# Input-projection weights: paired high/low tiles, and a DRAM scratch copy of the split weights reused by later token groups

A Trainium2 kernel in Tile, reviewed for correctness before it was run.

## The reference

~~~python
import math
import jax, jax.numpy as jnp
from jax import lax
import numpy as np
D_MODEL = 1024
BATCH = 1
SEQ = 2048
DEPTH = 1
DEC_BATCH = 8
DEC_SEQ = 16
PAST_LEN = 512
CHUNK = 64
D_MIX = 2 * D_MODEL
HEAD_DIM = 64
D_A = 3 * D_MIX // 8
H_A = D_A // HEAD_DIM
R_W = 64
R_A = 64
GN_EPS = 64e-5
D_B = 3 * D_MIX // 8
H_B = D_B // HEAD_DIM
N_GROUPS = 2
HPG = H_B // N_GROUPS
D_STATE = 128
CONV_W = 4
CONV_DIM = D_B + 2 * N_GROUPS * D_STATE
D_C = D_MIX - D_A - D_B
H_C = D_C // HEAD_DIM
SB_BLOCK = 128
W_SHIFT = 3 * D_A + R_W + R_A
O1 = W_SHIFT
O2 = O1 + D_A
O3 = O2 + D_B
O4 = O3 + CONV_DIM
O5 = O4 + H_B
O6 = O5 + D_C
O7 = O6 + D_C
O8 = O7 + D_C
N_IN = O8 + D_C
IN_SPLITS = (O1, O2, O3, O4, O5, O6, O7, O8)
kernel_name = 'hybrid_rwkv7_mamba2_stickbreaking_stream_step'
def rms_norm(x, w, eps=1e-6):
    xf = x.astype(jnp.float32)
    y = xf * lax.rsqrt(jnp.mean(xf * xf, axis=-1, keepdims=True) + eps)
    return (y * w.astype(jnp.float32)).astype(x.dtype)
def token_shift(u, prev, mu):
    u_prev = jnp.concatenate([prev.astype(u.dtype), u[:, :-1]], axis=1)
    return u + (u_prev - u) * mu, u[:, -1:]
def rwkv7_branch(ua, gate, S0, shift0, p):
    B, T, _ = ua.shape
    f32 = jnp.float32
    us, new_shift = token_shift(ua, shift0, p['rwkv_mu'])
    r, k, v, w_lo, a_lo = jnp.split(us, [D_A, 2 * D_A, 3 * D_A, 3 * D_A + R_W], axis=-1)
    w_log = -jax.nn.softplus(-(p['rwkv_w0'] + jnp.tanh(w_lo) @ p['rwkv_w2']).astype(f32)) - 0.5
    decay = jnp.exp(-jnp.exp(w_log))
    a = jax.nn.sigmoid((p['rwkv_a0'] + a_lo @ p['rwkv_a2']).astype(f32))
    heads = lambda t: t.astype(f32).reshape(B, T, H_A, HEAD_DIM)
    r, k, v, decay, a = heads(r), heads(k), heads(v), heads(decay), heads(a)
    kk = k * p['rwkv_k_k'].astype(f32).reshape(H_A, HEAD_DIM)
    kk = kk / jnp.maximum(jnp.sqrt(jnp.sum(kk * kk, axis=-1, keepdims=True)), 1e-12)
    k = k * (1.0 + (a - 1.0) * p['rwkv_k_a'].astype(f32).reshape(H_A, HEAD_DIM))
    def step(S, inp):
        r_t, w_t, k_t, v_t, rm_t, ad_t = inp
        sa = jnp.einsum('bhij,bhj->bhi', S, rm_t)
        S = S * w_t[:, :, None, :] + sa[..., None] * ad_t[:, :, None, :] + v_t[..., None] * k_t[:, :, None, :]
        return S, jnp.einsum('bhij,bhj->bhi', S, r_t)
    seq = tuple(t.swapaxes(0, 1) for t in (r, decay, k, v, -kk, kk * a))
    S_T, y = lax.scan(step, S0.astype(f32), seq)
    y = y.swapaxes(0, 1)
    mean = jnp.mean(y, axis=-1, keepdims=True)
    var = jnp.mean(jnp.square(y - mean), axis=-1, keepdims=True)
    y = (y - mean) * lax.rsqrt(var + GN_EPS) * p['rwkv_ln_w'].astype(f32).reshape(H_A, HEAD_DIM) \
        + p['rwkv_ln_b'].astype(f32).reshape(H_A, HEAD_DIM)
    y = y + jnp.sum(r * k * p['rwkv_r_k'].astype(f32), axis=-1, keepdims=True) * v
    out = y.reshape(B, T, D_A) * jax.nn.silu(gate.astype(f32))
    return out.astype(ua.dtype), S_T.astype(S0.dtype), new_shift.astype(shift0.dtype)
def ssd_chunked(x, dt, A, Bm, Cm, S0):
    Bsz, T = x.shape[:2]
    Q = math.gcd(T, CHUNK)
    nC = T // Q
    ch = lambda t: t.reshape(Bsz, nC, Q, *t.shape[2:])
    x, dt, Bm, Cm = ch(x), ch(dt), ch(Bm), ch(Cm)
    xdt = x * dt[..., None]
    a_cs = jnp.cumsum(dt * A, axis=2).transpose(0, 1, 3, 4, 2)
    tril = jnp.tril(jnp.ones((Q, Q), dtype=bool))
    seg = jnp.exp(jnp.where(tril, a_cs[..., :, None] - a_cs[..., None, :], -jnp.inf))
    scores = jnp.einsum('bcqgn,bcsgn->bcgqs', Cm, Bm)[:, :, :, None] * seg
    y_diag = jnp.einsum('bcgmqs,bcsgmp->bcqgmp', scores, xdt)
    decay_to_end = jnp.exp(a_cs[..., -1:] - a_cs)
    chunk_states = jnp.einsum('bcsgn,bcgms,bcsgmp->bcgmpn', Bm, decay_to_end, xdt)
    chunk_decay = jnp.exp(a_cs[..., -1])
    def step(S, inp):
        st, dec = inp
        return S * dec[..., None, None] + st, S
    S_T, S_in = lax.scan(step, S0, (chunk_states.swapaxes(0, 1), chunk_decay.swapaxes(0, 1)))
    S_in = S_in.swapaxes(0, 1)
    y_off = jnp.einsum('bcqgn,bcgmpn,bcgmq->bcqgmp', Cm, S_in, jnp.exp(a_cs))
    return (y_diag + y_off).reshape(Bsz, T, *x.shape[3:]), S_T
def mamba2_branch(z, xbc, dt_raw, S0, conv0, p):
    B, T, _ = xbc.shape
    f32 = jnp.float32
    xpad = jnp.concatenate([conv0.astype(xbc.dtype), xbc], axis=1)
    new_conv = xpad[:, T:]
    cw = p['ssm_conv_w'].astype(f32)
    conv = sum((xpad[:, i:i + T].astype(f32) * cw[i] for i in range(CONV_W)), start=p['ssm_conv_b'].astype(f32))
    xbc = jax.nn.silu(conv)
    xs, Bm, Cm = jnp.split(xbc, [D_B, D_B + N_GROUPS * D_STATE], axis=-1)
    xs = xs.reshape(B, T, N_GROUPS, HPG, HEAD_DIM)
    Bm = Bm.reshape(B, T, N_GROUPS, D_STATE)
    Cm = Cm.reshape(B, T, N_GROUPS, D_STATE)
    dt = jax.nn.softplus(dt_raw.astype(f32) + p['ssm_dt_bias'].astype(f32)).reshape(B, T, N_GROUPS, HPG)
    A = -jnp.exp(p['ssm_A_log'].astype(f32)).reshape(N_GROUPS, HPG)
    S0g = S0.astype(f32).reshape(B, N_GROUPS, HPG, HEAD_DIM, D_STATE)
    y, S_T = ssd_chunked(xs, dt, A, Bm, Cm, S0g)
    y = y + p['ssm_D'].astype(f32).reshape(N_GROUPS, HPG, 1) * xs
    y = y.reshape(B, T, D_B) * jax.nn.silu(z.astype(f32))
    y = rms_norm(y.reshape(B, T, N_GROUPS, D_B // N_GROUPS),
                 p['ssm_norm_w'].reshape(N_GROUPS, D_B // N_GROUPS), 1e-5).reshape(B, T, D_B)
    return y.astype(z.dtype), S_T.reshape(B, H_B, HEAD_DIM, D_STATE).astype(S0.dtype), new_conv.astype(conv0.dtype)
def stick_breaking_block(q, k, v, q_start):
    f32 = jnp.float32
    z = jnp.einsum('bhqd,bhkd->bhqk', q.astype(f32), k.astype(f32)) * (HEAD_DIM ** -0.5)
    q_pos = q_start + jnp.arange(q.shape[2])
    k_pos = jnp.arange(k.shape[2])
    causal = k_pos[None, :] < q_pos[:, None]
    log_keep = jnp.where(causal, jax.nn.log_sigmoid(-z), 0.0)
    log_tail = lax.cumsum(log_keep, axis=3, reverse=True) - log_keep
    att = jnp.where(causal, jnp.exp(jax.nn.log_sigmoid(z) + log_tail), 0.0)
    return jnp.einsum('bhqk,bhkd->bhqd', att, v.astype(f32))
def stick_breaking_branch(q, k, v, gate, k_cache, v_cache, p):
    B, T, _ = q.shape
    heads = lambda t: t.reshape(B, T, H_C, HEAD_DIM).transpose(0, 2, 1, 3)
    q = rms_norm(heads(q), p['sb_q_norm_w'])
    k = rms_norm(heads(k), p['sb_k_norm_w'])
    v = heads(v)
    P = k_cache.shape[2]
    k_all = jnp.concatenate([k_cache.astype(k.dtype), k], axis=2)
    v_all = jnp.concatenate([v_cache.astype(v.dtype), v], axis=2)
    outs = []
    for start in range(0, T, SB_BLOCK):
        end = min(T, start + SB_BLOCK)
        outs.append(stick_breaking_block(q[:, :, start:end], k_all[:, :, :P + end], v_all[:, :, :P + end], P + start))
    o = jnp.concatenate(outs, axis=2).transpose(0, 2, 1, 3).reshape(B, T, D_C)
    o = o * jax.nn.silu(gate.astype(jnp.float32))
    return o.astype(gate.dtype), k, v
def hybrid_layer(x, p, S_rwkv, shift, S_ssm, conv_buf, k_cache, v_cache):
    h = rms_norm(x, p['norm_w'])
    u = h @ p['w_in']
    ua, ga, zb, xbc, dtb, qc, kc, vc, gc = jnp.split(u, IN_SPLITS, axis=-1)
    oa, S_rwkv, shift = rwkv7_branch(ua, ga, S_rwkv, shift, p)
    ob, S_ssm, conv_buf = mamba2_branch(zb, xbc, dtb, S_ssm, conv_buf, p)
    oc, k_new, v_new = stick_breaking_branch(qc, kc, vc, gc, k_cache, v_cache, p)
    y = x + (jnp.concatenate([oa, ob, oc], axis=-1) @ p['w_out']).astype(x.dtype)
    return y, (S_rwkv, shift, S_ssm, conv_buf, k_new, v_new)
def setup_inputs(seed: int = 0) -> dict:
    key = jax.random.key(seed)
    ks = iter(jax.random.split(key, 40))
    f32 = jnp.float32
    nrm = lambda shape, s: s * jax.random.normal(next(ks), shape, f32)
    uni = lambda shape, lo, hi: jax.random.uniform(next(ks), shape, f32, minval=lo, maxval=hi)
    x_prompt = nrm((BATCH, SEQ, D_MODEL), 1.0)
    x_sample = nrm((DEC_BATCH, DEC_SEQ, D_MODEL), 1.0)
    state_rwkv = nrm((DEPTH, DEC_BATCH, H_A, HEAD_DIM, HEAD_DIM), 0.5)
    state_rwkv_shift = nrm((DEPTH, DEC_BATCH, 1, W_SHIFT), 1.0)
    state_ssm = nrm((DEPTH, DEC_BATCH, H_B, HEAD_DIM, D_STATE), 0.1)
    state_conv = nrm((DEPTH, DEC_BATCH, CONV_W - 1, CONV_DIM), 1.0)
    cache_sb_k = nrm((DEPTH, DEC_BATCH, H_C, PAST_LEN, HEAD_DIM), 1.0)
    cache_sb_v = nrm((DEPTH, DEC_BATCH, H_C, PAST_LEN, HEAD_DIM), 1.0)
    norm_w = 1.0 + nrm((DEPTH, D_MODEL), 0.02)
    w_in = nrm((DEPTH, D_MODEL, N_IN), D_MODEL ** -0.5)
    w_out = nrm((DEPTH, D_MIX, D_MODEL), 0.5 * D_MIX ** -0.5)
    rwkv_mu = uni((DEPTH, W_SHIFT), 0.0, 1.0)
    rwkv_w0 = uni((DEPTH, D_A), -4.0, 1.0)
    rwkv_w2 = nrm((DEPTH, R_W, D_A), 0.5 * R_W ** -0.5)
    rwkv_a0 = nrm((DEPTH, D_A), 0.5)
    rwkv_a2 = nrm((DEPTH, R_A, D_A), 0.5 * R_A ** -0.5)
    rwkv_k_k = 0.85 + nrm((DEPTH, D_A), 0.02)
    rwkv_k_a = 1.0 + nrm((DEPTH, D_A), 0.02)
    rwkv_r_k = nrm((DEPTH, H_A, HEAD_DIM), 0.1)
    rwkv_ln_w = 1.0 + nrm((DEPTH, D_A), 0.02)
    rwkv_ln_b = nrm((DEPTH, D_A), 0.02)
    ssm_conv_w = nrm((DEPTH, CONV_W, CONV_DIM), CONV_W ** -0.5)
    ssm_conv_b = nrm((DEPTH, CONV_DIM), 0.02)
    dt0 = jnp.exp(uni((DEPTH, H_B), math.log(1e-3), math.log(1e-1)))
    ssm_dt_bias = dt0 + jnp.log(-jnp.expm1(-dt0))
    ssm_A_log = jnp.log(uni((DEPTH, H_B), 1.0, 16.0))
    ssm_D = 1.0 + nrm((DEPTH, H_B), 0.1)
    ssm_norm_w = 1.0 + nrm((DEPTH, D_B), 0.02)
    sb_q_norm_w = 1.0 + nrm((DEPTH, HEAD_DIM), 0.02)
    sb_k_norm_w = 1.0 + nrm((DEPTH, HEAD_DIM), 0.02)
    return {'x_prompt': x_prompt, 'x_sample': x_sample,
            'state_rwkv': state_rwkv, 'state_rwkv_shift': state_rwkv_shift,
            'state_ssm': state_ssm, 'state_conv': state_conv,
            'cache_sb_k': cache_sb_k, 'cache_sb_v': cache_sb_v,
            'norm_w': norm_w, 'w_in': w_in, 'w_out': w_out,
            'rwkv_mu': rwkv_mu, 'rwkv_w0': rwkv_w0, 'rwkv_w2': rwkv_w2, 'rwkv_a0': rwkv_a0, 'rwkv_a2': rwkv_a2,
            'rwkv_k_k': rwkv_k_k, 'rwkv_k_a': rwkv_k_a, 'rwkv_r_k': rwkv_r_k,
            'rwkv_ln_w': rwkv_ln_w, 'rwkv_ln_b': rwkv_ln_b,
            'ssm_conv_w': ssm_conv_w, 'ssm_conv_b': ssm_conv_b, 'ssm_dt_bias': ssm_dt_bias,
            'ssm_A_log': ssm_A_log, 'ssm_D': ssm_D, 'ssm_norm_w': ssm_norm_w,
            'sb_q_norm_w': sb_q_norm_w, 'sb_k_norm_w': sb_k_norm_w}
def reference(x_prompt, x_sample, state_rwkv, state_rwkv_shift, state_ssm, state_conv, cache_sb_k, cache_sb_v,
              norm_w, w_in, w_out, rwkv_mu, rwkv_w0, rwkv_w2, rwkv_a0, rwkv_a2, rwkv_k_k, rwkv_k_a, rwkv_r_k,
              rwkv_ln_w, rwkv_ln_b, ssm_conv_w, ssm_conv_b, ssm_dt_bias, ssm_A_log, ssm_D, ssm_norm_w,
              sb_q_norm_w, sb_k_norm_w):
    bp, dtp = x_prompt.shape[0], x_prompt.dtype
    zero_rwkv = jnp.zeros((bp, H_A, HEAD_DIM, HEAD_DIM), dtp)
    zero_shift = jnp.zeros((bp, 1, W_SHIFT), dtp)
    zero_ssm = jnp.zeros((bp, H_B, HEAD_DIM, D_STATE), dtp)
    zero_conv = jnp.zeros((bp, CONV_W - 1, CONV_DIM), dtp)
    empty_kv = jnp.zeros((bp, H_C, 0, HEAD_DIM), dtp)
    yp, ys = x_prompt, x_sample
    new_p = [[] for _ in range(6)]
    new_s = [[] for _ in range(6)]
    for l in range(DEPTH):
        p = {'norm_w': norm_w[l], 'w_in': w_in[l], 'w_out': w_out[l],
             'rwkv_mu': rwkv_mu[l], 'rwkv_w0': rwkv_w0[l], 'rwkv_w2': rwkv_w2[l], 'rwkv_a0': rwkv_a0[l],
             'rwkv_a2': rwkv_a2[l], 'rwkv_k_k': rwkv_k_k[l], 'rwkv_k_a': rwkv_k_a[l], 'rwkv_r_k': rwkv_r_k[l],
             'rwkv_ln_w': rwkv_ln_w[l], 'rwkv_ln_b': rwkv_ln_b[l],
             'ssm_conv_w': ssm_conv_w[l], 'ssm_conv_b': ssm_conv_b[l], 'ssm_dt_bias': ssm_dt_bias[l],
             'ssm_A_log': ssm_A_log[l], 'ssm_D': ssm_D[l], 'ssm_norm_w': ssm_norm_w[l],
             'sb_q_norm_w': sb_q_norm_w[l], 'sb_k_norm_w': sb_k_norm_w[l]}
        yp, st_p = hybrid_layer(yp, p, zero_rwkv, zero_shift, zero_ssm, zero_conv, empty_kv, empty_kv)
        ys, st_s = hybrid_layer(ys, p, state_rwkv[l], state_rwkv_shift[l], state_ssm[l], state_conv[l],
                                cache_sb_k[l], cache_sb_v[l])
        for i in range(6):
            new_p[i].append(st_p[i])
            new_s[i].append(st_s[i])
    p_rwkv, p_shift, p_ssm, p_conv, p_k, p_v = [jnp.stack(t) for t in new_p]
    s_rwkv, s_shift, s_ssm, s_conv, s_k, s_v = [jnp.stack(t) for t in new_s]
    return (yp, ys, p_rwkv, p_shift, p_ssm, p_conv, p_k, p_v, s_rwkv, s_shift, s_ssm, s_conv, s_k, s_v)
_first_inputs = setup_inputs
def setup_inputs(seed=0):
    import zlib
    import numpy as np
    out = dict(_first_inputs(seed))
    spreads = {}
    factors = {}
    for name, (base, spread) in spreads.items():
        noise = np.random.default_rng([zlib.crc32(name.encode()), seed]).standard_normal(out[name].shape)
        drawn = base * np.exp(spread * noise) if base else spread * noise
        out[name] = __import__('jax').numpy.asarray(drawn.astype(out[name].dtype))
    for name, factor in factors.items():
        out[name] = (out[name] * factor).astype(out[name].dtype)
    return out
_narrow_inputs = setup_inputs
def setup_inputs(seed=0):
    out = dict(_narrow_inputs(seed))
    wider = {'cache_sb_k': 4.49,
     'rwkv_k_k': 6.5,
     'rwkv_k_a': 3.03,
     'rwkv_ln_w': 12.0,
     'rwkv_ln_b': 12.0,
     'ssm_D': 3.52,
     'ssm_norm_w': 11.08,
     'sb_q_norm_w': 12.0,
     'sb_k_norm_w': 3.03}
    for name, times in wider.items():
        mean = out[name].mean()
        out[name] = (mean + times * (out[name] - mean)).astype(out[name].dtype)
    return out
_drawn_inputs = setup_inputs
def setup_inputs(seed=0):
    import zlib
    import numpy as np
    out = dict(_drawn_inputs(seed))
    spreads = {}
    factors = {'sb_q_norm_w': 4.145}
    for name, (base, spread) in spreads.items():
        noise = np.random.default_rng([zlib.crc32(name.encode()), seed]).standard_normal(out[name].shape)
        drawn = base * np.exp(spread * noise) if base else spread * noise
        out[name] = __import__('jax').numpy.asarray(drawn.astype(out[name].dtype))
    for name, factor in factors.items():
        out[name] = (out[name] * factor).astype(out[name].dtype)
    return out
~~~

## The kernel before

This version passed the check below.

Parts that the change does not touch are left out, as marked.

~~~python
import math
from contextlib import ExitStack, contextmanager
import concourse.bass as bass
import concourse.tile as tile
from concourse import mybir
F32 = mybir.dt.float32
F32R = mybir.dt.float32r
BF16 = mybir.dt.bfloat16
I32 = mybir.dt.int32
AF = mybir.ActivationFunctionType
ALU = mybir.AluOpType
AX = mybir.AxisListType
PSUM = bass.MemoryType.PSUM
DRAM = bass.MemoryType.DRAM
D = 1024
SEQ = 2048
NS = 8
LS = 16
PAST = 512
NTOK = SEQ + NS * LS
WSH = 2432
C_R, C_K, C_V, C_LO, C_G = 0, 768, 1536, 2304, 2432
C_Z, C_X, C_DT = 3200, 3968, 5248
C_Q, C_SK, C_SV, C_SG = 5260, 5772, 6284, 6796
KAPPA = math.exp(-0.5)
NEG = -1.0e30
V_MU, V_W0, V_A0, V_KK, V_KA, V_RK, V_LNW, V_LNB = 0, 19, 25, 31, 37, 43, 49, 55
V_CW, V_CB, V_NW, V_SNW, V_QW, V_N = 61, 101, 111, 119, 125, 126
# ... lines 29 to 36 left out
class Group:
    def __init__(self, p0, np_, sample, pieces, units):
        self.p0, self.np, self.s = p0, np_, sample
        self.n = np_ + (NS * LS if sample else 0)
        self.nt = self.n // 128
        self.tiles = [(128 * i, p0 + 128 * i if 128 * i < np_ else None) for i in range(self.nt)]
        cut = lambda sizes: [Unit(self, sum(sizes[:i]), m) for i, m in enumerate(sizes)]
        self.pieces, self.units = cut(pieces), cut(units)
        self.pn = max(pieces)
    def tok(self, c):
        return self.p0 + c if c < self.np else SEQ + c - self.np
    def segs(self, c0, n):
        r = []
        if c0 < self.np:
            r.append((c0, min(n, self.np - c0), self.tok(c0)))
        if c0 + n > self.np:
            a = max(c0, self.np)
            r.append((a, c0 + n - a, self.tok(a)))
        return r
GROUPS = [
# ... lines 57 to 61 left out
UN = 256
class Plan:
    LAG = {"T": {"T": 0.11}, "S": {"S": 0.143, "T": 0.283, "V": 0.131, "G": 0.159}, "V": {"V": 0.127, "T": 0.233, "G": 0.155},
           "G": {"G": 0.11, "S": 0.488, "T": 0.151, "V": 0.074}, "Y": {}}
    BANK = (1 << 512) - 1
    AHEAD, WINDOW = ("pd", "pg"), 200
    DIVIDE = 0.26
    HALF = {"S": 0.11, "V": 0.11, "G": 0.19}
    OTHER = {"T": 0.197, "S": 0.12, "V": 0.128, "G": 0.07, "Y": 0.91}
# ... lines 71 to 83 left out
    def engine(self, e, eng):
        plan = self
        class Engine:
            def __getattr__(self, nm):
                f = getattr(eng, nm)
                def call(*a, **k):
                    return plan.take(e, nm, f, a, k) if plan.on else f(*a, **k)
                setattr(self, nm, call)
                return call
        return Engine()
    def take(self, e, nm, f, a, k):
        outs = [k[x] for x in ("out", "accum_out") if k.get(x) is not None]
        ins = [x for y, x in k.items() if y not in ("out", "accum_out") and hasattr(x, "tensor")]
        aps = [x for x in a if hasattr(x, "tensor")]
        if "out" not in k:
            outs.append(aps.pop(0))
        self.ops.append((e, nm, f, a, k, outs, ins + aps, self.bunch if e == "T" else None))
    def region(self, ap):
        pat, off = ap.ap, ap.offset
# ... lines 103 to 107 left out
        else:
            p0, n = 0, 1
        key = (dram, off, tuple((s, c) for s, c in pat))
        if key not in self.masks:
            spans = {off: 1}
            m = 0
# ... lines 114 to 121 left out
            for i in idx:
                lo, hi = i // u, (i + run - 1) // u
                m |= ((1 << (hi - lo + 1)) - 1) << lo
            self.masks[key] = m
        return ap.name, p0, p0 + n, self.masks[key]
    def cost(self, e, nm, a, k, outs, ins):
        if nm == "dma_start":
            return 0.05 if e == "Y" else 1.04
        if e == "T":
            n, m = math.prod(outs[0].shape[1:]), math.prod(ins[0].shape[1:])
            if nm == "transpose" or ins[0].dtype != F32:
                return 0.012 + n * (2 if ins[0].dtype == F32 else 1) / 2400
            return 0.01 + 2 * max(n / 1200, m / 1200)
        n = max(math.prod(x.shape[1:]) for x in outs + ins)
        half = self.HALF[e] if outs[0].shape[0] == 64 and outs[0].tensor.shape[0] == 128 else 0.0
        if e == "G":
            return half + (0.03 + n / 1200 if nm == "memset" else 0.15 + n / 470 if nm == "tensor_tensor" else 0.2 + n / 500)
        small = sum(1 for x in ins if math.prod(x.shape[1:]) == 1 and n > 1)
        if e == "V":
            rate = 450 if nm == "tensor_tensor_scan" else 960
            if n > 1 and any(x.ap[-1][0] != 1 for x in ins if math.prod(x.shape[1:]) == n):
                rate = 560 if nm == "tensor_tensor" else 960
            return half + 0.068 + n / rate + 0.06 * small
        return half + (0.05 if any(x.space == PSUM for x in ins) else 0.093) + n / 1200 + 0.093 * small
    @staticmethod
    def dma(out, in_):
        n = math.prod(out.shape) * 4
        return n, min(out.ap[-1][1] if out.ap[-1][0] == 1 else 1, in_.ap[-1][1] if in_.ap[-1][0] == 1 else 1) * 4
    def emit(self):
        self.on = False
        ops, N = self.ops, len(self.ops)
        self.ops = []
        preds = [set() for _ in range(N)]
# ... lines 155 to 158 left out
        first, begins = {}, [set() for _ in range(N)]
        for i, (e, nm, f, a, k, outs, ins, _) in enumerate(ops):
            for w, aps in ((False, ins), (True, outs)):
                for ap in aps:
# ... lines 163 to 165 left out
                    if tag is not None and ap.space != DRAM:
                        if name not in tiles:
                            tiles[name] = (tag, t.tag_meta.bufs)
                            touched[name] = set()
                            if name not in self.old:
                                fresh[i].append(name)
                                first[name] = i
                        if first.get(name, i) != i:
# ... lines 174 to 178 left out
                    if w and k.get("start"):
                        r = r[0], r[1] // 32 * 32, -(-r[2] // 32) * 32, self.BANK
                    l = acc.setdefault(name, [])
                    keep = []
                    for x in l:
                        j, p0, p1, m, w2 = x
                        if (w or w2) and p0 < r[2] and r[1] < p1 and m & r[3] and j != i:
                            preds[i].add(j)
                            if w and r[1] <= p0 and p1 <= r[2] and m & ~r[3] == 0:
                                continue
                        keep.append(x)
                    keep.append((i, r[1], r[2], r[3], w))
                    acc[name] = keep
        follow, member = {}, [False] * N
        for i, op in enumerate(ops):
            if op[7] is not None:
                follow.setdefault(op[7], []).append(i)
        follow = {l[0]: l[1:] for l in follow.values()}
        for i, l in follow.items():
# ... lines 198 to 205 left out
        cost = [self.cost(*op[:2], *op[3:7]) for op in ops]
        cols, act = {}, {}
        pe, ldw, part = None, [0.0] * N, [None] * N
        mode = lambda i: part[i] and part[i][0]
# ... lines 210 to 218 left out
        for i, op in enumerate(ops):
            if op[0] == "T":
                n = math.prod(op[5][0].shape[1:]) * (1 if op[6][0].dtype != F32 else 2 if op[1] == "transpose" else 4)
                cols[i] = (n, n * op[6][0].shape[0] / 128)
        succ = [[] for _ in range(N)]
        for i, ps in enumerate(preds):
            for j in ps:
                succ[j].append(i)
        soft = [[] for _ in range(N)]
        for i, ps in enumerate(begins):
            for j in ps:
                soft[j].append(i)
        eng = [op[0] for op in ops]
        load = [op[1] == "dma_start" for op in ops]
        lag = lambda j, i: self.OTHER["Y"] if load[j] else self.LAG[eng[j]].get(eng[i], self.OTHER[eng[j]])
        order = {}
        for i in range(N):
            for x in fresh[i]:
                order.setdefault(tiles[x][0], []).append(x)
        def add(l, a, b):
            l[a:b] = [v + 1 for v in l[a:b]]
        size, occ, span = {}, {}, {}
        free, left = {}, {x: len(s) for x, s in touched.items()}
        for tag, xs in order.items():
            n = max(b for t, b in tiles.values() if t == tag)
# ... lines 244 to 256 left out
        inorder = {t for t in occ if max(occ[t]) > size[t] or t.split("_")[0] not in self.AHEAD}
        todo = [len(p) + len(b) for p, b in zip(preds, begins)]
        ready = [0.0] * N
        clock = dict.fromkeys("TSVGY", 0.0)
        hw = dmac = 0.0
        lists = {e: [] for e in "TSVGY"}
        for i in range(N):
            if not todo[i] and not member[i]:
                lists[eng[i]].append(i)
        end, start, last, seq = [0.0] * N, [0.0] * N, {}, []
        after = {}
        banks = [{x.name for x in op[5] + op[6] if x.space == PSUM} for op in ops]
        bank = {}
        def place(i, t):
# ... lines 271 to 273 left out
            for x in fresh[i]:
                tag = tiles[x][0]
                _, old = free[tag].pop(0)
                order[tag].remove(x)
                order[tag].append(None)
                if span[x][0] > low:
                    add(occ[tag], low, span[x][0])
# ... lines 281 to 294 left out
            if e == "T":
                if act.get(int(t / 3.413) - 1, 0) < 3060:
                    cost[i] += cols[i][0] / 2400
                act[int(t / 3.413)] = act.get(int(t / 3.413), 0) + cols[i][1]
            if load[i]:
                clock[e] = t + cost[i]
                n, run = self.dma(ops[i][5][0], ops[i][6][0])
# ... lines 302 to 305 left out
            else:
                clock[e] = end[i] = t + cost[i]
            seq.append(i)
            done[i] = True
            while low < N and done[low]:
                low += 1
            for x in banks[i]:
                bank.setdefault(x, {})[e] = end[i] + self.OTHER[e]
            for l, d in ((succ[i], True), (soft[i], False)):
                for j in l:
                    todo[j] -= 1
                    ready[j] = max(ready[j], end[i] + lag(i, j) if d else t)
                    if not todo[j] and not member[j]:
                        lists[eng[j]].append(j)
            for ap in {x.name for x in ops[i][5] + ops[i][6]}:
                if ap in left:
                    left[ap] -= 1
                    if not left[ap]:
                        tag = tiles[ap][0]
                        if tag in free:
                            free[tag].append((max(end[j] + self.OTHER["Y" if load[j] else eng[j]] for j in touched[ap]), ap))
                            free[tag].sort(key=lambda x: x[0])
            return clock[e]
        while len(seq) < N:
            best = None
            for e, l in lists.items():
                c = clock[e]
                for i in l:
# ... lines 334 to 336 left out
                    for x in fresh[i]:
                        tag = tiles[x][0]
                        k = nth[tag] = nth.get(tag, -1) + 1
                        if len(free[tag]) <= k or order[tag][k] != x and (
                                tag in inorder or span[x][0] > low + self.WINDOW
                                or max(occ[tag][low:span[x][0]]) >= size[tag]):
# ... lines 343 to 364 left out
        for i in seq:
            e, nm, f, a, k = ops[i][:5]
            r = f(*a, **k).ins
            if e in prev:
                self.tc.add_manual_dep(r, prev[e], NOSYNC, reason="order of the engine")
            for j in after[i] + list(begins[i]):
                if eng[j] != e:
                    self.tc.add_manual_dep(r, ins[j], NOSYNC, reason="order of the buffers")
            ins[i] = prev[e] = r.name
        return max(clock.values())
NOSYNC = mybir.DependencyInfo(mybir.DependencyClass.NoSync, mybir.DependencyReason.DATA)
# ... lines 376 to 379 left out
def _build(ctx, tc, nc, A, O):
    plan = Plan(tc)
    V, S, G, T, Y = (plan.engine(e, x) for e, x in zip("VSGTY", (nc.vector, nc.scalar, nc.gpsimd, nc.tensor, nc.sync)))
    cp = ctx.enter_context(tc.tile_pool(name="const", bufs=1))
    ph = ExitStack()
    cp1 = ph.enter_context(tc.tile_pool(name="const1", bufs=1))
    wp = ph.enter_context(tc.tile_pool(name="w", bufs=2))
    sp = ph.enter_context(tc.tile_pool(name="small", bufs=2))
    spool = ph.enter_context(tc.tile_pool(name="sb", bufs=1))
    hp = ph.enter_context(tc.tile_pool(name="h", bufs=1))
    first = ExitStack()
    hps = first.enter_context(tc.tile_pool(name="hs", bufs=1))
    pp = ph.enter_context(tc.tile_pool(name="psum", bufs=2, space=PSUM))
    dr = ctx.enter_context(tc.tile_pool(name="scratch", bufs=1, space=DRAM))
    def pd(cols=512):
        return pp.tile([128, 512], F32, name="pd", tag="pd", bufs=3)
    def pg():
        return pp.tile([128, 512], F32, name="pg", tag="pg", bufs=3)
    def pz():
        return pp.tile([128, 512], F32, name="pz", tag="pz", bufs=1)
    def py():
        return pp.tile([128, 512], F32, name="py", tag="py", bufs=1)
# ... lines 402 to 406 left out
    def const(shape, name, dt=F32, pool=cp1):
        return pool.tile(shape, dt, name=name)
# ... lines 409 to 417 left out
    oT = dr.tile([16, 128, NTOK], F32, name="oT")
    qS = dr.tile([4, 128, 4, 2, 512], F32, name="qS")
    kS = dr.tile([4, 128, 4, 2, 512], F32, name="kS")
    qkS = [dr.tile([128, 4, 128], F32, name=f"qk{i}S") for i in range(2)]
    vS = dr.tile([1 + NTOK, 512], F32, name="vS")
    vdS = dr.tile([SEQ, 512], F32, name="vdS")
    acS = dr.tile([12, NTOK], F32, name="acS")
    gS = dr.tile([4, 128, NTOK], F32, name="gS")
    yS = dr.tile([NTOK, D], F32, name="yS")
    win = A["w_in"][0]
    wout = A["w_out"][0]
    xp = A["x_prompt"][0]
    xs = A["x_sample"].rearrange("b t d -> (b t) d")
    def xrows(p0):
        return xp[p0:p0 + 128, :] if p0 is not None else xs
    def small_rsqrt(ss, n, scale, eps, tag):
        m = sp.tile([128, n], F32, name="rq_m", tag=tag + "m")
        y = sp.tile([128, n], F32, name="rq_y", tag=tag + "y")
        t = sp.tile([128, n], F32, name="rq_t", tag=tag + "t")
        V.tensor_scalar(m, ss, scale, eps, ALU.mult, ALU.add)
        V.tensor_scalar(y.bitcast(I32), m.bitcast(I32), -0.5, 1597463007.0, ALU.mult, ALU.add)
        for _ in range(3):
            V.tensor_tensor(t, y, y, ALU.mult)
            V.scalar_tensor_tensor(t, t, -0.5, m, ALU.mult, ALU.mult)
            V.scalar_tensor_tensor(y, t, 1.5, y, ALU.add, ALU.mult)
        return y
    def split(raw, hi, lo, eng_hi=None, eng_lo=None):
        (eng_hi or S.copy)(hi, raw)
        (eng_lo or V).tensor_tensor(lo, raw, f32(hi), ALU.subtract)
    def wtile(n):
        return [wp.tile([128, 536], F32 if nm == "wraw" else F32R, name=nm, tag=nm, bufs=4 if nm == "wraw" else 5)[:, 0:n]
                for nm in ("wraw", "whi", "wlo")]
    def tw(n):
        return wp.tile([128, 536], F32, name="tw", tag="tw", bufs=4)[:, 0:n]
    def wsplit(raw, hi, lo, eng):
        S.copy(hi, raw)
        eng.tensor_tensor(lo, raw, f32(hi), ALU.subtract)
        return hi, lo
    def wload(cols):
        res = []
        for half in range(2):
            raw, hi, lo = wtile(512)
            Y.dma_start(raw.rearrange("p (k c) -> p k c", c=128),
                        win[512 * half:512 * half + 512, cols:cols + 128].rearrange("(k p) c -> p k c", p=128))
            res.append([x.rearrange("p (k c) -> p k c", c=128) for x in wsplit(raw, hi, lo, G)])
        return res
    def wload_n(spec):
        n = sum(c for _, c in spec)
        res = []
        for q in range(4):
            raw, hi, lo = wtile(2 * n)
            r3 = raw.rearrange("p (k c) -> p k c", c=n)
            o = 0
            for c0, cn in spec:
                Y.dma_start(r3[:, :, o:o + cn],
                            win[256 * q:256 * q + 256, c0:c0 + cn].rearrange("(k p) c -> p k c", p=128))
                o += cn
            res.append([x.rearrange("p (k c) -> p k c", c=n) for x in wsplit(raw, hi, lo, G)])
        return n, res
    def dense_t(h, w, c, n):
        hh, hl = h[0:2]
        p = pd()
        for k in range(8):
            wh, wl = w[k // 4]
            mm(p[:, :n], wh[:, k % 4, :], hh[:, k, c:c + n], start=k == 0, stop=False)
            mm(p[:, :n], wh[:, k % 4, :], hl[:, k, c:c + n], start=False, stop=False)
            mm(p[:, :n], wl[:, k % 4, :], hh[:, k, c:c + n], start=False, stop=k == 7)
        return p
    def dense_n(h, w, c):
        hh, hl = h[0:2]
        n, ws = w
        p = pd()
        for k in range(8):
# ... lines 491 to 494 left out
        return p
    def project_ab(t, nt, c0, cn, tiles, acc, xtile, every=3):
        n = 128 * nt
        cq = slice(c0, c0 + cn)
        pb = 512 // cn
        banks = [acc() for _ in range(-(-nt // pb))]
        ps = [banks[i // pb][:, cn * (i % pb):cn * (i % pb) + cn] for i in range(nt)]
        kn = 512 // n
        for k in range(12):
            if k % kn == 0:
# ... lines 505 to 507 left out
                V.tensor_tensor(ol, raw, f32(oh), ALU.subtract)
            if k % (512 // cn) == 0:
                kw = 512 // cn
                raw, wh, wl = [x[:, 0:512].rearrange("p (k c) -> p k c", c=cn) for x in tiles()]
                Y.dma_start(raw, wout[128 * k:128 * (k + kw), cq].rearrange("(k p) c -> p k c", p=128))
                wsplit(raw, wh, wl, V if k // kw % every == 0 else G)
            w1, w2 = wh[:, k % kw, :], wl[:, k % kw, :]
            for i in range(nt):
# ... lines 516 to 519 left out
        for i in range(nt):
            x = xtile()[:, 0:cn]
            Y.dma_start(x, (xp[t + 128 * i:t + 128 * i + 128] if t < SEQ else xs)[:, cq])
            V.tensor_tensor(x, x, ps[i], ALU.add)
            Y.dma_start(yS[t + 128 * i:t + 128 * i + 128, cq], x)
    def xhalf(p0, q):
        x = spool.tile([128, 512], F32, name="sraw", tag="sraw", bufs=2)
        Y.dma_start(x, xrows(p0)[:, 512 * q:512 * q + 512])
        return x
    def h_scale(tiles, xs=None):
        n = len(tiles)
        ss = sp.tile([128, 2, 5], F32, name="hss", tag="hss")
        for i, (c, p0) in enumerate(tiles):
# ... lines 533 to 535 left out
        s1 = sp.tile([128, 5], F32, name="hs1", tag="hs1")
# ... lines 537 to 539 left out
    def stage_h(g, rs, xs=None):
        ts = [hp.tile([128, 5120], F32R, name=x, tag=x) for x in ("hh", "hl")]
# ... lines 542 to 557 left out
    def sb_piece(g, h, kind, j, w=None):
        w = w or sb_weights(kind, j)
        for b in range(0, g.nt, 2):
            tl = g.tiles[b:b + 2]
            nt = len(tl)
            raw = spool.tile([128, 512], F32, name="sraw", tag="sraw", bufs=2).rearrange("p (i c) -> p i c", i=2)
            for i, (c, p0) in enumerate(tl):
# ... lines 565 to 569 left out
            if kind != "v":
                s4 = tw(256 * nt).rearrange("p (t d) -> p t d", d=64)
                G.tensor_tensor(s4, r4, r4, ALU.mult)
                ss = sp.tile([128, 8], F32, name="sss", tag="sss")
# ... lines 574 to 592 left out
            if kind == "v" and pt_:
                t, n = pt_[0], len(pt_)
                sh = tw(256 * n).rearrange("p (i c) -> p i c", i=n)
                Y.dma_start(sh, vS[t:t + 128 * n, 256 * j:256 * j + 256].rearrange("(i p) c -> p i c", p=128))
                G.tensor_tensor(sh, sh, raw[:, 0:n], ALU.subtract)
                Y.dma_start(vdS[t:t + 128 * n, 256 * j:256 * j + 256].rearrange("(i p) c -> p i c", p=128), sh)
            if kind != "v":
                dst = qS if kind == "q" else kS
                sc = vc(V_QW) if kind == "q" else 1.0
                for pr in range(2):
# ... lines 603 to 606 left out
                    if n:
                        hl_ = tw(512).bitcast(F32R).rearrange("p (x t) -> p x t", x=2)
                        hi, lo = hl_[:, 0, :n], hl_[:, 1, :n]
                        S.activation(hi, p[:, :n], AF.Identity, scale=sc)
                        V.scalar_tensor_tensor(lo, p[:, :n], sc, f32(hi), ALU.mult, ALU.subtract)
                        t = tl[0][1]
                        Y.dma_start(dst[2 * j + pr, :, t // 512, :, t % 512:t % 512 + n], f32(hl_[:, :, :n]))
# ... lines 614 to 617 left out
    def sb_gate(g, h, j):
        w = wload(C_SG + 128 * j)
        for u in g.pieces:
            p = dense_t(h, w, u.c0, u.n)
            o = tw(u.n)
# ... lines 623 to 629 left out
    def w2load(h, pr, pool):
        raw = wp.tile([128, 256], F32, name="w2l", bufs=1)
        hi, lo = [x[:, 512:768] for x in h[2:4]] or [pool.tile([128, 256], F32R, name=x, bufs=1) for x in ("w2h", "w2o")]
        for i, nm in enumerate(("rwkv_w2", "rwkv_a2")):
            for x in range(2):
                Y.dma_start(raw[64 * x:64 * x + 64, 128 * i:128 * i + 128], A[nm][0, :, 128 * pr:128 * pr + 128])
        return wsplit(raw, hi, lo, V)
    def shift(g, pool, p, u_, blk, us):
        n, np_ = u_.n, u_.np
# ... lines 639 to 654 left out
    NSCR = 2
    NCH = 10
    dA = [dr.tile([NCH * 8 * 1040], F32, name=f"dA{i}") for i in range(NSCR)]
    dD = [dr.tile([NCH * 8 * 2064 + 128], F32, name=f"dD{i}") for i in range(NSCR)]
# ... lines 659 to 666 left out
    def rwkv_pre(g, h, pool):
        w = wload(C_LO)
        ws, as_ = [x[:, 0:512] for x in h[2:4]] or [pool.tile([128, g.n], F32R, name=x, bufs=1) for x in ("ws", "as")]
        for u in g.pieces:
            n = u.n
            c = slice(u.c0, u.c0 + n)
# ... lines 673 to 682 left out
    def rwkv_dense(g, h, pr, pool, nms, D):
        for nm in nms:
            c0 = {"k": C_K, "r": C_R, "v": C_V, "g": C_G}[nm]
            w = wload(c0 + 128 * pr)
            if nm == "v":
                full = pool.tile([128, g.n + 128], F32, name="usv", tag="usv", bufs=2)
                G.memset(full[:, 0:64], 0.0)
                G.memset(full[:, 64 + g.n:128 + g.n], 0.0)
                D[nm] = full
                o = full[:, 64:64 + g.n]
            else:
                D[nm] = o = pool.tile([128, g.n], F32, name="us" + nm, tag="us" + nm, bufs=2 if nm == "k" else 1)
            for u in g.pieces:
                p = dense_t(h, w, u.c0, u.n)
                oc = o[:, u.c0:u.c0 + u.n]
                if nm == "g":
                    silu2(oc, p[:, :u.n], u.n)
                else:
                    shift(g, pool, p, u, c0 // 128 + pr, oc)
    def rwkv_prep(g, u, d, D, lo, pr, pool, NB, w2):
        n, np_, nch, ncp = u.n, u.np, u.nch, u.ncp
        ws, as_ = lo
        cu = slice(u.c0, u.c0 + n)
        r_s, k_s, v_f = D["r"][:, cu], D["k"][:, cu], D["v"][:, u.c0:u.c0 + n + 128]
        v_s = v_f[:, 64:64 + n]
        nb = 1 if u.tag else NB
        NT = 1
        def tmp(nm):
            return pool.tile([128, UN], F32, name=nm, tag=nm, bufs=NT)
# ... lines 712 to 717 left out
        r2 = sp.tile([128, 4], F32, name="r2", tag="r2")
        V.tensor_scalar(r2[:, 0:2 * nw], p[:, 0:2 * nw], 1e-24, None, ALU.max)
        V.reciprocal(r2[:, 0:2 * nw], r2[:, 0:2 * nw])
        rb = pool.tile([128, 2, 2, 64], F32, name="rb", tag="rb", bufs=NT)
# ... lines 722 to 742 left out
        EL = ELS = ELl = None
        if np_:
            EL = pool.tile([128, UN // 64, 65], F32, name="EL", tag="EL", bufs=NT)
            G.memset(EL[:, :, 0:1], 1.0)
            S.activation(EL[:, 0:ncp, 1:65], c[:, :np_].rearrange("p (c t) -> p c t", t=64), AF.Exp, scale=-KAPPA / 2)
            ELl = pool.tile([128, UN // 64], F32, name="ELl", tag="ELl", bufs=NB)
            G.tensor_copy(ELl[:, 0:ncp], EL[:, 0:ncp, 64])
        if u.s:
            ELS = pool.tile([128, 8, 17], F32, name="ELS", tag="ELS", bufs=1)
            G.memset(ELS[:, :, 0:1], 1.0)
            S.activation(ELS[:, :, 1:17], c[:, np_:n].rearrange("p (b t) -> p b t", t=16), AF.Exp, scale=-KAPPA / 2)
        EN = c
# ... lines 755 to 760 left out
        ST = pool.tile([128, nch, 2, 128], F32, name="ST", tag="ST" + u.tag, bufs=nb)
        BK = pool.tile([128, nch, 128], F32, name="BK", tag="BK", bufs=NT)
        for h in range(2):
# ... lines 764 to 770 left out
            if u.s:
                c4 = lambda x: x[o, np_:n].rearrange("p (c b t) -> p c b t", b=4, t=16)
                e4 = ELS[o].rearrange("p (c b) t -> p c b t", b=4)
                for c_ in range(2):
                    V.scalar_tensor_tensor(ST[o, ncp + c_, h, 0:64].rearrange("p (b t) -> p b t", t=16), c4(q)[:, c_],
                                           nkk, e4[:, c_, :, 0:16], ALU.mult, ALU.mult)
                    V.tensor_tensor(ST[o, ncp + c_, h, 64:128].rearrange("p (b t) -> p b t", t=16), c4(r_s)[:, c_],
                                    e4[:, c_, :, 1:17], ALU.mult)
            cn = lambda x: x[o, :n].rearrange("p (c t) -> p c t", t=64)
            ob_, ok_ = (0, 64) if h == 0 else (64, 0)
            V.scalar_tensor_tensor(BK[o, :, ob_:ob_ + 64], cn(ba), hkk, cn(EN), ALU.mult, ALU.mult)
            (G if h else V).tensor_tensor(BK[o, :, ok_:ok_ + 64], cn(km), cn(EN), ALU.mult)
        m = nch
        GB = pool.tile([128, nch, 128 if u.s else 64], F32, name="GB", tag="GB" + u.tag, bufs=nb)
        BG = None
        if not u.s:
            BG = pool.tile([128, nch, 2, 128], F32, name="BG", tag="BG", bufs=nb)
# ... lines 788 to 806 left out
        RV = pool.tile([128, nch, 2, 64], F32, name="RV", tag="RV" + u.tag, bufs=nb)
# ... lines 808 to 811 left out
        if u.s:
            BKn = pool.tile([128, nch, 128], F32, name="BKn", tag="BKn" + u.tag, bufs=nb)
# ... lines 814 to 832 left out
        bo = pool.tile([128, n], F32, name="bo", tag="bo" + u.tag, bufs=nb)
        V.tensor_tensor(bo, p[:, :n], v_s, ALU.mult)
        d.update(EL=ELl, ELS=ELS, ST=ST, GB=GB, BKn=BKn, BG=BG, RV=RV, bo=bo)
    def rwkv_inv(g, uds, ix, pool):
# ... lines 837 to 842 left out
        P = 8 * n
        AT = pool.tile([P, 16, 16], F32, name="AT", tag="AT", bufs=nb)
        DN = pool.tile([P, 16, 16], F32, name="DN", tag="DN", bufs=nb)
        DX = pool.tile([P, 16, 16], F32, name="DX", tag="DX", bufs=nb)
# ... lines 847 to 850 left out
        for j in range(1, 15):
            r, n_ = 15 - j, j + 1
            pr_ = pool.tile([P, 8, 8], F32, name="fs", tag="fs", bufs=1).rearrange("p a b -> p (a b)")[:, 0:r * n_]
# ... lines 854 to 860 left out
        for u, d in uds:
            Da = pool.tile([128, u.nch, 128], F32, name="Da", tag="Da" + u.tag, bufs=1 if u.tag else 2)
# ... lines 863 to 870 left out
    def rwkv_inv2(u, d, pool, NB):
# ... lines 872 to 875 left out
        U = Dn
# ... lines 877 to 883 left out
        Tt = pool.tile([128, nq, 128], F32, name="Tt", tag="Tt", bufs=2)
# ... lines 885 to 887 left out
        R = Dt
        for k in range(3):
# ... lines 890 to 895 left out
            if k < 2:
                R = GB
# ... lines 898 to 902 left out
    def rwkv_chain_p(u, d, pr, pool, prv, nxt):
        ST, BG, RV, EL, Tt = (d[x] for x in ("ST", "BG", "RV", "EL", "T"))
        hs = (slice(0, 64), slice(64, 128))
        Ysb = pool.tile([128, u.nch // 2, 2, 64], F32, name="Ysb", tag="Ysb", bufs=2)
        ZY = pool.tile([128, u.nch, 2, 64], F32, name="ZY", tag="ZY", bufs=1)
# ... lines 908 to 912 left out
        for c_ in range(u.nch):
            zp = pz()
            SE = pool.tile([128, 64], F32, name="SE", tag="SE", bufs=2)
# ... lines 916 to 935 left out
    def rwkv_chain(u, d, pr, pool, S0T, prv, nxt):
# ... lines 937 to 939 left out
        Ysb = pool.tile([128, UN // 64, 64], F32, name="Ysb", tag="Ysb", bufs=2)
# ... lines 941 to 945 left out
        if u.s:
            Sn = S0T
            SM = pool.tile([128, 4, 128], F32, name="SM", tag="s0r", bufs=1)
# ... lines 949 to 951 left out
        for c_ in range(u.nch):
# ... lines 953 to 963 left out
            if not smp:
                SE = pool.tile([128, 64], F32, name="SE", tag="SE", bufs=2)
# ... lines 966 to 978 left out
            Z = pool.tile([128, 64], F32, name="Z", tag="Z", bufs=3)
# ... lines 980 to 1014 left out
    def rwkv_out(g, u, d, gate, pr, Ysb, pool):
        n, m = u.n, u.nch
        y3 = Ysb[:, 0:m, :]
        mean = sp.tile([128, 6], F32, name="gmean", tag="gmean")
# ... lines 1019 to 1021 left out
        sq = pool.tile([128, UN], F32, name="ysq", tag="oo", bufs=1 if g.s else 2)
        s3 = sq[:, 0:n].rearrange("p (c v) -> p c v", v=64)
        G.tensor_tensor(s3, y3, y3, ALU.mult)
        var = sp.tile([128, 6], F32, name="gvar", tag="gvar")
# ... lines 1026 to 1037 left out
        o = pool.tile([128, UN], F32, name="oo", tag="oo", bufs=1 if g.s else 2)
# ... lines 1039 to 1043 left out
    def rwkv_states_in(pr, pool):
        S0T = pool.tile([128, 8, 64], F32, name="S0T", tag="S0T", bufs=1)
        for q in range(2):
            raw = pool.tile([64, 4, 128], F32, name="s0r", tag="s0r", bufs=1)
# ... lines 1048 to 1055 left out
    def rwkv_states_out(pr, Sn, pool):
        for q in range(2):
            res = pool.tile([64, 4, 128], F32, name="s1r", tag="s0r", bufs=1)
            p = py()
            for b in range(4):
                trn(p[0:64, 128 * b:128 * b + 128], Sn[:, 4 * q + b, :])
            S.copy(res, p[0:64].rearrange("p (b k) -> p b k", k=128))
            for b in range(4):
                Y.dma_start(O["s_rwkv"][0, 4 * q + b, 2 * pr:2 * pr + 2].rearrange("h v k -> v h k"),
                            res[:, b, :].rearrange("v (h k) -> v h k", h=2))
    def stage_rwkv(g, h, dpool, NB):
        lo = rwkv_pre(g, h, dpool)
        ds = [[dict() for _ in g.units] for pr in range(6)]
        Ds = [dict() for pr in range(6)]
# ... lines 1070 to 1134 left out
    def ssd_dt(g, pool):
        nt = g.nt
        x = dtv[:, 0:nt, :]
        e = pool.tile([128, 5, 12], F32, name="dte", tag="dte", bufs=1)
# ... lines 1139 to 1141 left out
        dt = pool.tile([128, 5, 12], F32, name="dt", tag="dt", bufs=1)
        V.tensor_tensor(dt[:, 0:nt], e[:, 0:nt], x, ALU.max)
        da = pool.tile([128, 5, 12], F32, name="da", tag="da", bufs=1)
# ... lines 1145 to 1151 left out
        acs = pool.tile([128, 5, 12], F32, name="acs", tag="acs", bufs=1)
        V.tensor_copy(acs[:, 0:nt], p4[:, :, 0, :])
        ex = pool.tile([128, 5, 2, 12], F32, name="ex", tag="ex", bufs=1)
# ... lines 1155 to 1191 left out
    def ssd_parts(g, h, pool, nb):
# ... lines 1193 to 1196 left out
        def conv(gr, j):
            kb = (3 * gr + j) if j < 3 else (6 + gr if j == 3 else 8 + gr)
            w = wload(C_X + 128 * kb)
            o = st[gr, j] = pool.tile([128, g.n], F32, name=f"xc{j}", tag=f"xc{j}", bufs=nb)
# ... lines 1201 to 1203 left out
        def scan(gr, ti):
            c, p0 = g.tiles[ti]
            if ti == 0:
                st["y", gr] = pool.tile([128, nt, 384], F32, name="ysb", tag="ysb", bufs=nb)
# ... lines 1208 to 1211 left out
        def gates(j):
            w = wload_n([(C_Z + 256 * j, 256)])
            if j == 1:
                z1 = st["z"] = pool.tile([128, nt, 128], F32, name="zz", tag="zz", bufs=1)
# ... lines 1216 to 1229 left out
        def norm(gr):
            ysb = st["y", gr]
            ss = sp.tile([128, 5], F32, name="nss", tag="nss")
# ... lines 1233 to 1255 left out
    def ssd_tile(g, gr, c, p0, ti, xc, dt, acs, ex, ysb, pool, nb):
# ... lines 1257 to 1265 left out
        xdt, xD, xe = [pool.tile([128, 384], F32, name=x, tag=x, bufs=nb) for x in ("xdt", "xD", "xe")]
# ... lines 1267 to 1272 left out
        Bn = pool.tile([128, 128], F32, name="Bn", tag="Bn", bufs=nb)
        S.copy(Bn, p[:, 0:128])
        mm(p[:, 128:256], xc[3][:, cs], xc[4][:, cs])
        sc = pool.tile([128, 128], F32, name="sc", tag="sc", bufs=2)
        V.tensor_tensor(sc, p[:, 128:256], triS if smp else tri, ALU.mult)
        ab = pool.tile([128, 6, 128], F32, name="ab", tag="ab", bufs=2)
        Y.dma_start(ab, acS[hg, tg:tg + 128].unsqueeze(0).to_broadcast([128, 6, 128]))
        if smp:
            cd = sp.tile([128, 6, 8], F32, name="cdS", tag="cdS")
            S.activation(cd, ab.rearrange("p h (b t) -> p h b t", t=16)[:, :, :, 15], AF.Exp)
        else:
            cd = sp.tile([128, 6], F32, name="cd", tag="cd")
            S.activation(cd, ab[:, :, 127], AF.Exp)
        M = ab
# ... lines 1287 to 1300 left out
        else:
            CM = pool.tile([128, 8, 128], F32, name="CM", tag="CM", bufs=1)
# ... lines 1303 to 1305 left out
            for b in range(NS):
                raw = pool.tile([128, 3, 128], F32, name="s0", tag="s0", bufs=nb)
# ... lines 1308 to 1311 left out
                s0 = pool.tile([128, 384], F32, name="s0T", tag="s0T", bufs=2)
                S.copy(s0, p[:, 0:384])
                mm(yf[:, 0:384], CM[:, b, :], s0, b == 0, b == 7)
                xm = pool.tile([128, 384], F32, name="xm", tag="xm", bufs=nb)
# ... lines 1316 to 1323 left out
                s1 = pool.tile([128, 3, 128], F32, name="s1", tag="s1", bufs=nb)
# ... lines 1325 to 1329 left out
        V.tensor_tensor(yy, yy, yd[:, 0:384], ALU.add)
    def pieces(g, h, what):
        return [lambda kind=x[0], j=int(x[1]): sb_piece(g, h, kind, j) for x in what.split()]
    def proj_parts(g):
# ... lines 1334 to 1337 left out
        return r
    def spread(fill, parts, lo, hi):
        for i, f in enumerate(parts):
            fill.setdefault(lo + i * (hi - lo + 1) // len(parts), []).append(f)
# ... lines 1342 to 1349 left out
    pool = early.enter_context(tc.tile_pool(name="m", bufs=1))
    nwb = const([128, D], "nwb")
    xt = []
    for i, (c, p0) in enumerate(g.tiles):
        xt.append([pool.tile([128, 640], F32, name="x0", tag=f"xc{i}", bufs=2)[:, 0:512] for q in range(2)])
# ... lines 1355 to 1470 left out
    a = pool.tile([128, 2, 128], F32, name="a", tag="sh")
# ... lines 1472 to 1478 left out
    b = pool.tile([128, 2, 128], F32, name="b", tag="sh")[0:120]
# ... lines 1480 to 1511 left out
    with tc.tile_pool(name="r0", bufs=1) as pool:
# ... lines 1513 to 1531 left out
    with tc.tile_pool(name="r", bufs=1) as pool:
# ... lines 1533 to 1560 left out
    with tc.tile_pool(name="fin", bufs=1) as pool:
        r = pool.tile([64, 6, 128], F32, name="r")
# ... lines 1563 to 1569 left out
        s = pool.tile([128, 6, 128], F32, name="s")
# ... lines 1571 to 1578 left out
        u = pool.tile([128, 4, 128], F32, name="u")
# ... lines 1580 to 1588 left out
    pp = ctx.enter_context(tc.tile_pool(name="psum2", bufs=1, space=PSUM))
    def psum2(tag, bufs):
        return lambda: pp.tile([128, 512], F32, name=tag, tag=tag, bufs=bufs)
    zt, pt, ot_, acct = psum2("zt", 3), psum2("pt", 2), psum2("ot", 1), psum2("acc", 2)
    plan.on = True
    kp = ctx.enter_context(tc.tile_pool(name="att", bufs=2))
    zeros = kp.tile([128, 528], F32, name="zeros", bufs=1)
    G.memset(zeros, 0.0)
    vlr = kp.tile([16, 512], F32, name="vlr", bufs=1)
    Y.dma_start(vlr, vS[1:1 + SEQ].rearrange("(a p) c -> p a c", p=128)[127])
    vlT = kp.tile([128, 4, 16], F32, name="vlT", bufs=1)
# ... lines 1600 to 1603 left out
    def ring(tag):
        return kp.tile([128, 536], F32R if tag in ("ph", "pl") else F32, name=tag, tag=tag, bufs=4)
    def tiles():
        return [ring(x)[:, 0:512] for x in ("pr", "ph", "pl")]
    def xtile():
        return kp.tile([128, 512], F32, name="xr", tag="xr", bufs=4)
    def keep():
        return kp.tile([128, 528], F32, name="ke", tag="ke", bufs=4)
    def prod():
        return kp.tile([128, 529], F32, name="I", tag="I", bufs=12)
    def sample_load():
        QS, KS, oS = [kp.tile([128, 4, 128], F32, name=x, bufs=1) for x in ("QS", "KS", "oS")]
# ... lines 1616 to 1618 left out
    def att_sample(b, QS, KS, oS):
# ... lines 1620 to 1624 left out
        vn = kp.tile([16, 512], F32, name="vn", bufs=2)
# ... lines 1626 to 1634 left out
        qb = kp.tile([128, 4, 32], F32, name="qb", bufs=2)
# ... lines 1636 to 1658 left out
        aT = kp.tile([128, 5, 128], F32, name="aTS", bufs=2)
# ... lines 1660 to 1670 left out
    def gated(o, j, t, n, oh, ol):
        g = kp.tile([128, 512], F32, name="gy", tag="gy", bufs=2)[:, 0:n]
# ... lines 1673 to 1676 left out
    def att_pair(pr, q0, oc):
        nk = q0 // 512 + 1
        qt = []
        for h in range(2):
            qt.append(kp.tile([128, 512], F32R, name="qt", tag="qt", bufs=4))
# ... lines 1682 to 1685 left out
        for j in range(nk - 1, -1, -1):
            diag = j == nk - 1
            kk = []
            for h in range(2):
                kk.append(kp.tile([128, 1024], F32R, name="kk", tag="kk", bufs=6))
                for x in range(2):
                    Y.dma_start(f32(kk[h][64 * x:64 * x + 64]), kS[pr, 64 * h:64 * h + 64, j].rearrange("p x t -> p (x t)"))
            vv = kp.tile([128, 4, 128], F32, name="vv", tag="vv", bufs=4)
            Y.dma_start(vv, vdS[512 * j:512 * j + 512, 128 * pr:128 * pr + 128].rearrange("(i p) c -> p i c", p=128))
            for sub in range(2):
                nb = 2 * sub + 2 if diag else 4
                aT = [kp.tile([128, 4, 256], F32, name="aT", tag="aT", bufs=5) for _ in range(2)]
# ... lines 1698 to 1743 left out
    wch = kp.tile([128, 4, D], F32R, name="wch", bufs=1)
    wcl = kp.tile([128, 4, D], F32R, name="wcl", bufs=1)
# ... lines 1746 to 1751 left out
    def att_stage(q0, before, fill):
        oh = kp.tile([128, 4, 512], F32R, name="och", tag="och", bufs=1)
        ol = kp.tile([128, 4, 512], F32R, name="ocl", tag="ocl", bufs=1)
        for pr in range(4):
            oc = kp.tile([128, 512], F32, name="oc", tag="oc", bufs=2)
# ... lines 1757 to 1772 left out
    oh = kp.tile([128, 4, 128], F32R, name="osh", bufs=1)
    ol = kp.tile([128, 4, 128], F32R, name="osl", bufs=1)
# ... lines 1775 to 1780 left out
_INS = ["x_prompt", "x_sample", "state_rwkv", "state_rwkv_shift", "state_ssm", "state_conv", "cache_sb_k", "cache_sb_v",
# ... lines 1782 to 1784 left out
_OUTS = [("y_p", (1, 2048, 1024)), ("y_s", (8, 16, 1024)), ("p_rwkv", (1, 1, 12, 64, 64)), ("p_shift", (1, 1, 1, 2432)),
# ... lines 1786 to 1789 left out
def kernel(**inputs):
# ... lines 1791 to 1797 left out
    for name in _INS:
        a = _np.ascontiguousarray(inputs[name])
        arrays[f"in_{name}"] = a
        A[name] = nc.dram_tensor(f"in_{name}", a.shape, _mybir.dt.from_np(a.dtype), kind="ExternalInput").ap()
    for name, shape in _OUTS:
        O[name] = nc.dram_tensor(f"out_{name}", shape, F32, kind="ExternalOutput").ap()
# ... lines 1804 to 1808 left out
~~~

## The change

Each token group multiplies by the same input weights, and until now each group loaded them raw and split them again into a rounded high part and a remainder. The new `wparts` does the split once per weight block, stores both parts in a DRAM scratch tile, and lets later groups load the finished pair with one DMA. To allow that, the two separate tags `whi` and `wlo` become one tile `whl` of shape `[128, 2, 536]`. This takes the repeated copies and subtractions off ScalarE and GpSimd.

~~~diff
--- before.py
+++ after.py
@@ -443,11 +443,29 @@
         return y
     def split(raw, hi, lo, eng_hi=None, eng_lo=None):
         (eng_hi or S.copy)(hi, raw)
         (eng_lo or V).tensor_tensor(lo, raw, f32(hi), ALU.subtract)
+    def whl(n):
+        return wp.tile([128, 2, 536], F32R, name="whl", tag="whl", bufs=5)[:, :, 0:n]
+    def wraw(n):
+        return wp.tile([128, 536], F32, name="wraw", tag="wraw", bufs=4)[:, 0:n]
     def wtile(n):
-        return [wp.tile([128, 536], F32 if nm == "wraw" else F32R, name=nm, tag=nm, bufs=4 if nm == "wraw" else 5)[:, 0:n]
-                for nm in ("wraw", "whi", "wlo")]
+        x = whl(n)
+        return wraw(n), x[:, 0], x[:, 1]
+    wS = {}
+    def wparts(key, q, pieces, n, load):
+        x = whl(n)
+        if q not in wS.setdefault(key, []):
+            if not wS[key]:
+                wS[key].append(dr.tile([pieces, 128, 2, n], F32, name=f"wS{len(wS)}"))
+            wS[key].append(q)
+            raw = wraw(n)
+            load(raw)
+            wsplit(raw, x[:, 0], x[:, 1], G)
+            Y.dma_start(wS[key][0][q], f32(x))
+        else:
+            Y.dma_start(f32(x), wS[key][0][q])
+        return x[:, 0], x[:, 1]
     def tw(n):
         return wp.tile([128, 536], F32, name="tw", tag="tw", bufs=4)[:, 0:n]
     def wsplit(raw, hi, lo, eng):
         S.copy(hi, raw)
@@ -455,25 +473,25 @@
         return hi, lo
     def wload(cols):
         res = []
         for half in range(2):
-            raw, hi, lo = wtile(512)
-            Y.dma_start(raw.rearrange("p (k c) -> p k c", c=128),
-                        win[512 * half:512 * half + 512, cols:cols + 128].rearrange("(k p) c -> p k c", p=128))
-            res.append([x.rearrange("p (k c) -> p k c", c=128) for x in wsplit(raw, hi, lo, G)])
+            def load(raw):
+                Y.dma_start(raw.rearrange("p (k c) -> p k c", c=128),
+                            win[512 * half:512 * half + 512, cols:cols + 128].rearrange("(k p) c -> p k c", p=128))
+            res.append([x.rearrange("p (k c) -> p k c", c=128) for x in wparts(cols, half, 2, 512, load)])
         return res
     def wload_n(spec):
         n = sum(c for _, c in spec)
         res = []
         for q in range(4):
-            raw, hi, lo = wtile(2 * n)
-            r3 = raw.rearrange("p (k c) -> p k c", c=n)
-            o = 0
-            for c0, cn in spec:
-                Y.dma_start(r3[:, :, o:o + cn],
-                            win[256 * q:256 * q + 256, c0:c0 + cn].rearrange("(k p) c -> p k c", p=128))
-                o += cn
-            res.append([x.rearrange("p (k c) -> p k c", c=n) for x in wsplit(raw, hi, lo, G)])
+            def load(raw):
+                r3 = raw.rearrange("p (k c) -> p k c", c=n)
+                o = 0
+                for c0, cn in spec:
+                    Y.dma_start(r3[:, :, o:o + cn],
+                                win[256 * q:256 * q + 256, c0:c0 + cn].rearrange("(k p) c -> p k c", p=128))
+                    o += cn
+            res.append([x.rearrange("p (k c) -> p k c", c=n) for x in wparts(tuple(spec), q, 4, 2 * n, load)])
         return n, res
     def dense_t(h, w, c, n):
         hh, hl = h[0:2]
         p = pd()
~~~

## The check

The check is the build for the chip, then a run in the instruction-level simulator with its race detector on. The run must end, and the outputs must be finite and agree with the reference within bounds. The ways it can end:

A. it passes
B. a data race: two accesses to the same memory (SBUF, PSUM or DRAM) that nothing orders, a PSUM bank conflict among them
C. a semaphore race: a wait that different increments can meet, or an increment or clear that is not ordered with a wait and can change what the wait sees
D. deadlock or hang: instructions wait on each other for ever, whether the build finds the cycle, the simulator stops, or the run times out
E. NaN or inf turns up in an output or on the way
F. wrong values: finite, but they differ from the reference by more than the check allows
G. a read of memory that was never written or still holds another tile's data, or an access out of bounds
H. the build refuses the kernel: no space, an operand or instruction that the hardware rules do not allow, or a check of the builder such as low-precision accumulation
I. the chip stops the program with an error

## The review, before the run

**Cache logic.** `wS[key]` is a list that holds the DRAM tile first, then the pieces already stored. On the first `wload(cols)`, q=0 finds an empty list, creates the tile, appends 0, splits and stores. q=1 finds `[tile, 0]`, appends 1, splits and stores. The next group finds both and takes the `else` branch. So each piece is stored in call order before any load of it. `q not in` also compares an integer with a tile object; ordinary Python equality gives False.

**Keys and names.** `wload` keys are integers and `wload_n` keys are tuples of pairs, so they cannot meet. One key always implies one `pieces` and one `n`. The name `f"wS{len(wS)}"` is evaluated after `setdefault` inserted the key, so every name is new. Existing lists such as `dA` already make several scratch tiles this way, each with its own `dr.tile` call and a numbered name.

**Closures.** `load(raw)` captures `half` or `q`, but it is called inside the same iteration.

**DRAM store then load.** Both are DMAs on `Y`. Sharing a queue would not order them, as the Trainium skill's "DMA: Bandwidth & Descriptors" states. The scratch is a pool tile, however, so the framework tracks the read after write and adds the semaphore. `vS` is already written and read back this way. `Plan` also records the dependency within a batch.

**Coverage.** The store writes `[128, 2, n]` from `x = whl(n)`. `x[:, 0]` is filled by `S.copy` and `x[:, 1]` by the GpSimd subtraction, each over all n columns. In `wload_n` the `spec` DMAs fill all 2·n raw columns, so nothing unwritten reaches the scratch. Columns n to 535 of each half are neither stored nor read.

**Slots.** Five `whl` tiles replace five `whi` and five `wlo`. Per partition that is 5·2·536·4 = 21440 bytes both before and after. `wload` needs two tiles and `wload_n` four, within five. The store is one more reader holding the slot, but it is recorded right after its split and waits only on ScalarE and GpSimd. Running in program order therefore never needs a sixth tile.

**First writers of `whl`.** The writer is ScalarE on the split path and the DMA on the cached path. The tag is not in `AHEAD`, so the plan keeps code order, and across engines `add_manual_dep` puts a tile's first write behind the accesses to the tile whose slot it takes. The low half reads the high half, so GpSimd or VectorE cannot touch the tile ahead of its first write. This is the place that deserves the least trust, because an unseen part of `Plan` decides it. Tags such as `s0r` already have both DMA and ScalarE first writers.

**`wtile` in `project_ab`.** It now returns a tuple of three `[128, n]` views instead of a list. Unpacking and `x[:, 0:512]` still work. The visible allocations leave no other user of the old tags.

**Types.** `f32(x)` bitcasts a three-dimensional view, as `f32(hl_[:, :, :n])` already did. DRAM and SBUF sides are both F32, so the sync queue does no cast. Loading an F32R tile by DMA through `f32` is already done for `kk`.

**Numerics.** The stored bits are the already rounded high part and its remainder. A later group sees exactly what a fresh split would give.

**Space in DRAM.** The scratch is at most about 1024·7308·2·4 bytes, roughly 60 MB, small against HBM.

**PSUM.** No PSUM tag, accumulation flag or order of the matmuls in the code changes.

Chances: A 0.87, B 0.02, C 0.01, D 0.04, E 0.01, F 0.01, G 0.01, H 0.03, I 0.00.

Forecast: A

## The result

The version passed the check. It also gave the right result on a Trainium2 chip.

## Which parts matter

Each of these was run through the same check:

- the change without its part at lines 459 to 462 (from `raw, hi, lo = wtile(512)`) of the kernel before: passed the check
- the change without its part at lines 468 to 475 (from `raw, hi, lo = wtile(2 * n)`) of the kernel before: passed the check

## Why

The riskiest place is the DRAM round trip: one group stores a weight pair and a later group loads it.

Both DMAs are issued on `Y`, and one queue does not order them. They name the same pool tile, `wS[key][0][q]`, so the load is a tracked read after the store's write. The kernel already relies on this for `vS`, written and read back as scratch. A raw address that the tracking did not know would have left the load free to fetch unfinished bytes.

The branch is really taken. `NTOK` is 2048 + 128, which is 17 tiles of 128 tokens. The `hh` and `hl` tiles of 5120 columns hold eight blocks of 640, so a group has at most five tiles and there are at least four groups. Each needs the input projections, so the passing run covers the `else` path.

The bookkeeping marks each piece separately. `wS[key].append(q)` follows the test `q not in wS.setdefault(key, [])`, so q=1 is still split and stored after q=0 created the tile. Had only the key been recorded, q=1 would have been loaded from scratch that nothing had written.

The keys keep blocks apart: an integer from `wload`, `tuple(spec)` from `wload_n`. Keying `wload_n` by its first column alone would mix blocks of different shape only if two specs began at the same column, and here none do. The name `f"wS{len(wS)}"` grows with each new key. Each new key also makes its own `dr.tile` call, so no other key shares its scratch.

Before storing, `wsplit(raw, x[:, 0], x[:, 1], G)` fills both halves over all n columns, and `f32(x)` covers exactly those. Storing the full 536 columns would have read unwritten bytes whenever n is smaller.

For slots, five `whl` tiles replace five `whi` and five `wlo`, so as many weight pairs can be alive as before. The bytes are equal too: 5·2·536·4 against 10·536·4. The added store is recorded straight after its split, so it waits on nothing later in the code.

The first writer of a `whl` tile is now ScalarE on one path and a DMA on the other. The planner still takes the tag in code order: `whl` is not in `AHEAD`, so it falls in `inorder`, and the test `order[tag][k] != x and (` blocks an out-of-turn start. Between engines, `add_manual_dep` with "order of the buffers" puts a new tile's first write behind the accesses to the tile whose slot the plan gives it.

The values cannot drift. The stored bits are the rounded high part and its remainder, moved F32 to F32, so a reload equals a fresh split.

The two partial runs passed as well. With `wload` left on `wtile`, the scratch serves only the four-piece blocks; with `wload_n` left there, only the two-piece ones. Each conversion therefore stands alone, and `wtile` and `wparts` can share the `whl` tag.

These runs do not isolate any single safeguard: none removed the piece test or the planner's ordering, so those slips are argued from code and not run. They also say nothing about speed.

## On a chip

The version did give the right result on a Trainium2 chip, which is the fact the simulator pass alone would have left open. What remains is timing: the Trainium skill's "DMA: Bandwidth & Descriptors" says DMAs on one queue may finish their writes out of order, so the reload rests on the completion wait, and how often the chip was run is not shown.

## The review in hindsight

The forecast was right. The deciding step was tracing `wparts` call by call, "q=1 finds `[tile, 0]`, appends 1, splits and stores", together with ordering the reload by the tracked scratch tile and not by the queue.

Two arguments were weaker than they needed to be. The slot argument counted "`wload` needs two tiles and `wload_n` four, within five", yet `sb_piece(g, h, kind, j, w=None)` accepts weights loaded beforehand, so more than one block may be held. The firmer point is that five pairs were available before the change and five are available after, with the earlier version passing.

The place named as least trusted was said to be decided by an unseen part of `Plan`. Much of it is visible: the `inorder` line, the test on `order[tag][k] != x`, and the "order of the buffers" dependencies.

## What to carry to other kernels

When a change caches a computed tile in DRAM, walk the first call and the second for every piece of a key: each piece must be stored before any load of it, and each key must have scratch that no other key shares. Order the reload by a tracked dependency or a completion wait, never by the two DMAs sharing a queue. When two buffer tags merge into one, compare how many pairs can be alive before and after, and check which engine writes first on each path.
